# A change to a kernel

A Trainium2 kernel in Tile. Each change is traced through the code before it is run; then its result is given, and at the end why.

## The inputs

From the reference program:

~~~python
D_MODEL = 2048
BATCH = 1
SEQ = 256
DEPTH = 2
N_EVEN = (DEPTH + 1) // 2
N_ODD = DEPTH // 2
D_FF = 4096
GDN_HEADS = 8
GDN_DK = 128
GDN_DV = 128
GDN_QK_W = GDN_HEADS * GDN_DK
GDN_V_W = GDN_HEADS * GDN_DV
CONV_K = 4
CHUNK = 64
POOL_WINDOWS = (2, 4, 8, 16)
POOL_GROUPS = 4
POOL_W = D_MODEL // 2
POOL_GROUP_W = POOL_W // POOL_GROUPS
EVEN_IN = 2 * GDN_QK_W + 2 * GDN_V_W + 2 * GDN_HEADS + POOL_W
EVEN_MIX = GDN_V_W + POOL_W
MLA_HEADS = 16
Q_LORA = 512
KV_LORA = 512
NOPE = 128
ROPE = 64
V_HEAD = 128
QK_HEAD = NOPE + ROPE
ODD_IN = Q_LORA + KV_LORA + ROPE
ROPE_THETA = 10000.0
Q_BLOCK = 128
EPS = 1e-6
kernel_name = 'hybrid_gdn_pool_mla_macaron'
~~~

The reference program's inputs, by name, type and shape:

~~~text
x: float32 [1, 256, 2048]
positions: int32 [1, 256]
ffn1_norm: float32 [2, 2048]
ffn1_w_gate: float32 [2, 2048, 4096]
ffn1_w_up: float32 [2, 2048, 4096]
ffn1_w_down: float32 [2, 4096, 2048]
mix_norm: float32 [2, 2048]
ffn2_norm: float32 [2, 2048]
ffn2_w_gate: float32 [2, 2048, 4096]
ffn2_w_up: float32 [2, 2048, 4096]
ffn2_w_down: float32 [2, 4096, 2048]
hyb_w_in: float32 [1, 2048, 5136]
gdn_conv: float32 [1, 4, 3072]
gdn_a_log: float32 [1, 8]
gdn_dt_bias: float32 [1, 8]
gdn_out_norm: float32 [1, 128]
pool_w: float32 [1, 4, 256, 256]
pool_scale: float32 [1, 1024]
hyb_w_out: float32 [1, 2048, 2048]
mla_w_in: float32 [1, 2048, 1088]
mla_q_norm: float32 [1, 512]
mla_kv_norm: float32 [1, 512]
mla_w_q_up: float32 [1, 512, 3072]
mla_w_kv_up: float32 [1, 512, 4096]
mla_q_head_norm: float32 [1, 192]
mla_k_head_norm: float32 [1, 192]
mla_w_out: float32 [1, 2048, 2048]
~~~

## The kernel

This version passes the check below.

~~~python
from contextlib import ExitStack
import numpy as np
import concourse.bass as bass
import concourse.tile as tile
from concourse import bass_utils, mybir
from concourse._compat import with_exitstack
F32 = mybir.dt.float32
F32R = mybir.dt.float32r
BF16 = mybir.dt.bfloat16
I32 = mybir.dt.int32
AF = mybir.ActivationFunctionType
ALU = mybir.AluOpType
AX = mybir.AxisListType
PSUM = bass.MemoryType.PSUM
P = 128
S = 256
D = 2048
KT = 16
DFF = 4096
NF = 32
EPS = 1e-6
EXTRA = 64
APART = 528
SINGLE = (16, 0)
VALUES = (48, 48)
GH = 8
MH = 16
NEG = -1e30
TWO_PI = 6.283185307179586
C1 = 6.28125
C2 = float(np.float32(1.93500518798828125e-3))
C3 = TWO_PI - C1 - C2
MAGIC = 12582912.0
PI_LO = 3.1415925
CG = ["sgt", "tri", "m16", "m32", "m64", "bd16", "e16", "neg"]
GDN_BANKS = 4, 4
MLA_BANKS = 4, 4
LAG = 1500.0
POOL_ORDER = [6, 7, 4, 5, 2, 3, 0, 1]
LN_EXP = "natural_log_exp_and_others"
SILU = "silu_and_others"
class Chains:
    def __init__(self):
        self.clock = 0.0
        self.live = []
    def spawn(self, gen, after=(), delay=0.0):
        c = dict(gen=gen, wake=self.clock + delay, after=list(after), done=False)
        self.live.append(c)
        return c
    def poll(self):
        for c in list(self.live):
            if c["done"] or c["wake"] > self.clock or not all(a["done"] for a in c["after"]):
                continue
            try:
                r = next(c["gen"])
                if isinstance(r, (list, tuple)):
                    c["after"], c["wake"] = list(r), self.clock
                else:
                    c["after"], c["wake"] = [], self.clock + r
            except StopIteration:
                c["done"] = True
                self.live.remove(c)
    def wait(self, ready):
        while not ready():
            ws = [c["wake"] for c in self.live if all(a["done"] for a in c["after"])]
            self.clock = max(self.clock, min(ws))
            self.poll()
class LateList:
    def __init__(self, get, n):
        self.get, self.n = get, n
    def __len__(self):
        return self.n
    def __getitem__(self, k):
        return self.get(k)
class Builder:
    def __init__(self, ctx, tc, ins, out):
        self.ctx, self.tc, self.nc, self.i, self.out = ctx, tc, tc.nc, ins, out
        self.act_set = None
        self.last_table = None
        pool = lambda name, bufs, **kw: ctx.enter_context(tc.tile_pool(name=name, bufs=bufs, **kw))
        self.cst = pool("cst", 1)
        self.xp = pool("xp", 1)
        self.wp = pool("wp", 4)
        self.tp = pool("tp", 2)
        self.ps = pool("ps", 1, space=PSUM)
        self.n = 0
        self.recent = list(range(8))
        self.ch = Chains()
    def nm(self, s):
        self.n += 1
        return f"{s}_{self.n}"
    def behind(self, inst, earlier):
        dep = mybir.DependencyInfo(mybir.DependencyClass.NoSync, mybir.DependencyReason.DATA)
        self.tc.add_manual_dep(inst.ins, earlier.ins.name, dep, reason="issue order")
    def table(self, which, out, in_, func, **kw):
        nc = self.nc
        if which != self.act_set:
            ld = nc.scalar.preload_act_table_set(which)
            if self.last_table is not None:
                self.behind(ld, self.last_table)
            self.last_table = ld
            self.act_set = which
        a = nc.scalar.activation(out, in_, func, **kw)
        self.behind(a, self.last_table)
        self.last_table = a
        return a
    def banks(self, mm, aux):
        recent = self.recent
        self.bank = {"mm": sorted(range(mm), key=recent.index), "aux": sorted(range(8 - aux, 8), key=recent.index)}
    def psum(self, tag):
        q = self.bank[tag]
        q.append(q.pop(0))
        self.recent.remove(q[-1])
        self.recent.append(q[-1])
        return self.ps.tile([P, 512], F32, tag=f"bank{q[-1]}", name=self.nm(tag))
    def tmp(self, shape, tag, bufs=2, dtype=F32):
        return self.tp.tile(shape, dtype, tag=tag, bufs=bufs, name=self.nm(tag))
    def split_hi_lo(self, dst, src, scale=None):
        nc = self.nc
        if scale is None:
            nc.scalar.copy(dst[:, 0, :], src)
            nc.vector.tensor_tensor(dst[:, 1, :], src, dst[:, 0, :].bitcast(F32), op=ALU.subtract)
        else:
            nc.scalar.activation(dst[:, 0, :], src, AF.Copy, scale=scale)
            nc.vector.scalar_tensor_tensor(
                dst[:, 1, :], src, scale, dst[:, 0, :].bitcast(F32), op0=ALU.mult, op1=ALU.subtract
            )
    def raw_tile(self):
        return self.wp.tile([P, 2048], F32, tag="raw", bufs=3, name=self.nm("raw"))
    def weight_tiles(self):
        return [self.wp.tile([P, 1024 + EXTRA], F32R, tag=tag, bufs=4, name=self.nm(tag)) for tag in ("whi", "wlo")]
    def split(self, hi, lo, src):
        self.last_cast = self.nc.scalar.copy(hi, src)
        self.nc.vector.tensor_tensor(lo, src, hi.bitcast(F32), op=ALU.subtract)
    def piece(self, raw, h, side):
        hi, lo = (t[:, c : c + 1024] for t, c in zip(self.weight_tiles(), side))
        self.split(hi, lo, raw[:, h : h + 1024])
        return hi, lo
    def couple(self, t):
        return t[:, 0 : 2 * APART].rearrange("p (u c) -> p u c", u=2)[:, :, 0:512]
    def both(self, raw, h):
        hi, lo = (self.couple(t) for t in self.weight_tiles())
        self.split(hi, lo, raw[:, h : h + 1024].rearrange("p (u c) -> p u c", u=2))
        return [(hi[:, u, :], lo[:, u, :]) for u in (1, 0)]
    def paired_weights(self, slabs):
        for ap in slabs:
            for c in range(0, ap.shape[1], 2048):
                raw = self.raw_tile()
                self.nc.sync.dma_start(raw, ap[:, c : c + 2048])
                for h in (0, 1024):
                    yield self.both(raw, h)
    def mm(self, out, lhsT, rhs, start=True, stop=True):
        n = int(np.prod(rhs.shape[1:]))
        rate = 4 if rhs.dtype == F32 or (rhs.dtype == F32R and n < 256) else 1
        self.ch.clock += max(n * rate, 64) / 2.4
        return self.nc.tensor.matmul(out, lhsT, rhs, start=start, stop=stop)
    def step(self, ps, ws, act, first, last, turn=False):
        whole = act.rearrange("p a t -> p (a t)")
        def high():
            for o, (hi, lo) in zip(ps, ws):
                self.last_mm = self.mm(o, hi, whole, start=first, stop=last and turn)
        def low():
            for o, (hi, lo) in list(zip(ps, ws))[::-1]:
                self.last_mm = self.mm(o[:, 0:S], lo, act[:, 0, :], start=False, stop=last and not turn)
        for f in ((low, high) if turn else (high, low)):
            f()
    def pair(self, stream, acts, turn=False):
        K = len(acts)
        ps = [self.psum("mm") for _ in range(2)]
        for k in range(K):
            if k % 4 == 0:
                pieces = next(stream)
            c = slice(k % 4 * P, k % 4 * P + P)
            self.ch.wait(lambda: acts[k] is not None)
            last = k == K - 1
            self.step(ps, [(hi[:, c], lo[:, c]) for hi, lo in pieces], acts[k], k == 0, last, turn and last)
            self.ch.poll()
        return ps
    def lone(self, slab, acts):
        raw = self.raw_tile()
        self.nc.sync.dma_start(raw, slab)
        ps = self.psum("mm")
        for k in range(KT):
            if k % 8 == 0:
                hi, lo = self.piece(raw, 128 * k, SINGLE)
            c = slice(k % 8 * P, k % 8 * P + P)
            self.step([ps], [(hi[:, c], lo[:, c])], acts[k], k == 0, k == KT - 1)
            self.ch.poll()
        return ps
    def joined(self, out, ps, R):
        self.nc.scalar.copy(out, ps[:, S : 2 * S])
        self.nc.vector.tensor_tensor(out, ps[:, 0:S], out, op=ALU.add)
        self.nc.vector.tensor_tensor(out, out, R, op=ALU.mult)
    def mm3(self, ps, wh, wl, act, first, last):
        self.mm(ps[:, 0:256], wh, act[:, 0, :], start=first, stop=False)
        self.mm(ps[:, 0:256], wh, act[:, 1, :], start=False, stop=False)
        self.mm(ps[:, 0:256], wl, act[:, 0, :], start=False, stop=last)
    def squares(self, dst, src):
        nc = self.nc
        sq = self.tmp([P, dst.shape[2]], f"sqf{dst.shape[2]}", 2)
        nc.scalar.square(sq, src)
        nc.scalar.square(dst[:, 0, :], src)
        nc.gpsimd.tensor_tensor(dst[:, 1, :], sq, dst[:, 0, :].bitcast(F32), op=ALU.subtract)
    def total(self, out, which, sq):
        self.mm(out, which, sq[:, 0, :], start=True, stop=False)
        self.mm(out, which, sq[:, 1, :], start=False, stop=True)
    def rsqrt(self, out, ss, scale, newton, tag="rs"):
        nc = self.nc
        shp = [out.shape[0], int(np.prod(out.shape[1:]))]
        eps = self.eps[: shp[0], :]
        if not newton:
            self.table(LN_EXP, out, ss, AF.Ln, scale=scale, bias=eps)
            self.table(LN_EXP, out, out, AF.Exp, scale=-0.5)
            return
        ln = self.tmp(shp, tag + "l", 1)
        self.table(LN_EXP, ln, ss, AF.Ln, scale=scale, bias=eps)
        r = self.tmp(shp, tag + "r", 1)
        m = self.tmp(shp, tag + "m", 1)
        self.table(LN_EXP, r, ln, AF.Exp, scale=-0.5)
        nc.vector.tensor_scalar(m, ss, scale, EPS, op0=ALU.mult, op1=ALU.add)
        nc.vector.tensor_tensor(m, m, r, op=ALU.mult)
        nc.vector.tensor_tensor(m, m, r, op=ALU.mult)
        nc.vector.tensor_scalar(m, m, -0.5, 1.5, op0=ALU.mult, op1=ALU.add)
        nc.vector.tensor_tensor(out, r, m, op=ALU.mult)
    def token_major(self, r, out):
        ps = self.psum("aux")
        for t in range(2):
            self.nc.tensor.matmul(ps[:, t : t + 1], r[:, t * P : t * P + P], self.ident[:, 0:1], start=True, stop=True)
        self.nc.vector.tensor_copy(out, ps[:, 0:2])
        return out
    def constants(self, gain):
        nc = self.nc
        self.ca = self.cst.tile([P, 2, P], F32, name="ca")
        self.gains = self.cst.tile([P, 6, KT], F32, name="gains")
        self.eps = self.cst.tile([P, 1], F32, name="eps")
        self.ident, self.ones = self.ca[:, 0, :], self.ca[:, 1, :]
        self.ones_r = self.cst.tile([P, P], F32R, name="ones_r")
        nc.vector.memset(self.eps, EPS)
        nc.scalar.dma_start(self.gains, self.i["gains"])
        self.warm_up()
        self.begin_norm(gain)
        self.x = []
    def warm_up(self):
        z = self.tmp([P, S], "sq")
        self.nc.vector.memset(z, 0.0)
        self.banks(7, 1)
        ps = self.psum("aux")
        for n in range(8):
            self.nc.tensor.matmul(ps[:, 0:S], z[:, 0:P], z, start=n == 0, stop=n == 7)
    def load_rest(self):
        self.nc.sync.dma_start(self.ca, self.i["ca"])
        last = self.last_cast
        self.behind(self.nc.scalar.copy(self.ones_r, self.ones), last)
        for d in range(KT):
            self.feed_squares(d, d < 6, last)
    def begin_norm(self, gain):
        self.gain = gain
        self.xg = [None] * KT
        self.acc = self.tmp([P, S], "acc", 1)
    def feed_parts(self, d):
        t = self.xp.tile([P, 2, S], F32R, tag=f"xg{d}", name=self.nm("xg"))
        self.split_hi_lo(t, self.x[d], self.gains[:, self.gain, d : d + 1])
        self.xg[d] = t
    def feed_squares(self, d, pool, earlier=None):
        nc = self.nc
        eng = nc.gpsimd if pool else nc.vector
        dst = self.acc if d == 0 else self.tmp([P, S], "sq")
        if pool:
            eng.tensor_tensor(dst, self.x[d], self.x[d], op=ALU.mult)
        else:
            a = nc.scalar.square(dst, self.x[d])
            if earlier is not None:
                self.behind(a, earlier)
        if d > 0:
            eng.tensor_tensor(self.acc, self.acc, dst, op=ALU.add)
    def feed_norm(self, d):
        self.feed_parts(d)
        self.feed_squares(d, d < KT - 2)
    def end_norm(self, after):
        ps = self.psum("aux")
        m = self.nc.tensor.matmul(ps[:, :S], self.ones, self.acc, start=True, stop=True)
        self.behind(m, after)
        R = self.tp.tile([P, S], F32, tag="R", bufs=1, name=self.nm("R"))
        self.rsqrt(R, ps[:, :S], 1.0 / D, True)
        return R
    def add_residual(self, d, ps, half):
        x = self.x[d]
        for c in (slice(S, 2 * S), slice(0, S)):
            if half:
                self.nc.vector.scalar_tensor_tensor(x, ps[:, c], 0.5, x, op0=ALU.mult, op1=ALU.add)
            else:
                self.nc.vector.tensor_tensor(x, ps[:, c], x, op=ALU.add)
    def project(self, slabs, acts, half, after):
        st = self.paired_weights([slabs[d] for d in range(KT // 2)])
        for d in range(0, KT, 2):
            for e, ps in enumerate(self.pair(st, acts)):
                self.add_residual(d + e, ps, half)
                after(d + e)
    def ffn(self, wgu, wd, after, start=False):
        nc, tc = self.nc, self.tc
        with tc.tile_pool(name=self.nm("gp"), bufs=1) as gp:
            self.banks(6, 2)
            xg = self.xg
            def opening():
                ps = [[self.psum("mm") for _ in range(2)] for _ in range(2)]
                for c in range(4):
                    x = self.xp.tile([P, 4, S], F32, tag=f"x{c}", name=f"x{c}")
                    self.x += [x[:, k, :] for k in range(4)]
                    raw = self.raw_tile()
                    tiles = [self.weight_tiles() for _ in range(2)]
                    n = 2 if c == 0 else 4
                    for k0 in range(0, 4, n):
                        nc.sync.dma_start(x[:, k0 : k0 + n, :], self.i["x"][:, 4 * c + k0 : 4 * c + k0 + n, :])
                        cols = slice(P * k0, P * (k0 + n))
                        quad = lambda t: t.rearrange("p (u c) -> p u c", u=2)[:, :, cols]
                        for f in range(2):
                            nc.sync.dma_start(quad(raw[:, 1024 * f : 1024 * f + 1024]), quad(wgu[f][:, 1024 * c : 1024 * c + 1024]))
                        for m in range(k0, k0 + n):
                            self.feed_parts(4 * c + m)
                        ws = []
                        for f in range(2):
                            hi, lo = (self.couple(t)[:, :, cols] for t in tiles[f])
                            self.split(hi, lo, quad(raw[:, 1024 * f : 1024 * f + 1024]))
                            ws.append([(hi[:, u, :], lo[:, u, :]) for u in (1, 0)])
                        for m in range(n):
                            d = 4 * c + k0 + m
                            w = slice(P * m, P * m + P)
                            for f in range(2):
                                last = d == KT - 1
                                self.step(ps[f], [(hi[:, w], lo[:, w]) for hi, lo in ws[f]], xg[d], d == 0, last, last and f == 1)
                self.load_rest()
                return ps
            def gated(pg, pu):
                t, u = (gp.tile([P, S], F32, tag=n, bufs=3, name=self.nm(n)) for n in ("t", "u"))
                self.joined(t, pg, R)
                self.table(SILU, t, t, AF.Silu)
                self.joined(u, pu, R)
                nc.vector.tensor_tensor(u, u, t, op=ALU.mult)
                gt = gp.tile([P, 2, S], F32R, name=self.nm("g"))
                self.split_hi_lo(gt, u)
                return gt
            early = opening() if start else []
            st = self.paired_weights([wgu[f] for f in range(len(early), NF)])
            g, R = [], None
            if early:
                R = self.end_norm(self.last_mm)
            for f in range(NF):
                ps = early.pop(0) if early else self.pair(st, xg, R is None)
                if R is None:
                    R = self.end_norm(self.last_mm)
                g.append(gated(*ps))
            self.project(wd, g, True, after)
    def store(self, d):
        self.nc.scalar.dma_start(self.out[:, d, :], self.x[d])
def gdn(b, after):
    nc, tc, i, ch, mm = b.nc, b.tc, b.i, b.ch, b.mm
    tt = nc.vector.tensor_tensor
    stt = nc.vector.scalar_tensor_tensor
    ts_ = nc.vector.tensor_scalar
    blk = [slice(0, P), slice(P, 2 * P)]
    flat = lambda t: t.rearrange("p a s -> p (a s)")
    with tc.tile_pool(name="ga", bufs=1) as ga, tc.tile_pool(name="gd", bufs=1) as gp:
        b.banks(*GDN_BANKS)
        grid = ["nx", "y"] + [f"h{k}" for k in range(4, 8)] + [f"U{k}" for k in range(4)]
        tl = lambda shape, tag, bufs=1, dtype=F32: (ga if tag in grid else gp).tile(
            shape, dtype, tag=tag, bufs=bufs, name=b.nm(tag))
        par = tl([P, 144], "par")
        nc.scalar.dma_start(par, i["gpar"])
        cw = par[:, 0:96].rearrange("p (c k) -> p c k", k=4)
        alog, dtb = par[:, 96:112], par[:, 112:128]
        onorm, pscale = par[:, 128:129], par[:, 129:137]
        raw = tl([P, KT, 16], "cb", 2)
        nc.scalar.dma_start(raw, i["wab"])
        wab = tl([P, KT, 2, 16], "h7", 1, F32R)
        nc.scalar.copy(wab[:, :, 0, :], raw)
        tt(wab[:, :, 1, :], raw, wab[:, :, 0, :].bitcast(F32), op=ALU.subtract)
        cg = tl([P, len(CG), P], "cg")
        nc.scalar.dma_start(cg, i["cg"])
        C = {n: cg[:, k, :] for k, n in enumerate(CG)}
        mask2 = tl([P, 2, P], "mask2", 1, BF16)
        for t in range(2):
            nc.scalar.copy(mask2[:, t, :], C["neg"])
        identb = tl([P, P], "identb", 1, BF16)
        nc.scalar.copy(identb, b.ident)
        xg = b.xg
        st = b.paired_weights([i["wgi"][u] for u in range(20)])
        R = None
        def units():
            nonlocal R
            ps = b.pair(st, xg, R is None)
            if R is None:
                R = b.end_norm(b.last_mm)
            return ps
        def conv(cts):
            cb = tl([P, 2, 260], "cb", 2)
            y = tl([P, 2, S], "y", 4)
            for u, (ct, ps) in enumerate(zip(cts, units())):
                nc.gpsimd.memset(cb[:, u, 0:3], 0.0)
                b.joined(cb[:, u, 3:259], ps, R)
                nc.scalar.activation(y[:, u, :], cb[:, u, 0:S], AF.Copy, scale=cw[:, ct, 0:1])
                for j in range(1, 4):
                    stt(y[:, u, :], cb[:, u, j : j + S], cw[:, ct, j : j + 1], y[:, u, :], op0=ALU.mult, op1=ALU.add)
            return y
        sm = lambda tag: tl([P, 2, 8], tag)
        ab, na, e1, u1, l1 = (tl([P, 2, 16], n) for n in ("ab", "na", "e1", "u1", "l1"))
        g, beta, nbeta, ea = (sm(n) for n in ("g", "beta", "nbeta", "ea"))
        eab = tl([P, 16], "eab")
        eAs, neB = tl([P, 8], "eAs"), tl([P, 8], "neB")
        eA = eab[:, 0:8]
        def gates():
            pab = b.psum("aux")
            for k in range(KT):
                mm(pab[0:32, :], flat(wab[:, k]), flat(xg[k]), start=k == 0, stop=k == KT - 1)
            sab = tl([32, 512], "dec", 2)
            nc.vector.tensor_copy(sab, pab[0:32, :])
            yield 2 * LAG
            Rt = b.token_major(R, tl([P, 2], "Rt"))
            ps = b.psum("aux")
            for t in range(2):
                c = slice(16 * t, 16 * t + 16)
                for a in range(2):
                    mm(ps[:, c], sab[:, S * a + P * t : S * a + P * t + P], C["e16"][0:32, 0:16], start=a == 0, stop=a == 1)
            for t in range(2):
                ts_(ab[:, t, :], ps[:, 16 * t : 16 * t + 16], Rt[:, t : t + 1], None, op0=ALU.mult)
            tt(ab[:, :, 0:8], ab[:, :, 0:8], dtb.rearrange("p (t h) -> p t h", t=2), op=ALU.add)
            ts_(na, ab, -1.0, None, op0=ALU.mult)
            tt(na, na, ab, op=ALU.min)
            b.table(LN_EXP, e1, na, AF.Exp)
            ts_(u1, e1, 1.0, None, op0=ALU.add)
            b.table(LN_EXP, l1, u1, AF.Ln)
            b.table(LN_EXP, ea, alog.rearrange("p (t h) -> p t h", t=2), AF.Exp)
            ts_(u1, u1, -1.0, None, op0=ALU.add)
            tt(u1, e1, u1, op=ALU.subtract)
            tt(l1, l1, u1, op=ALU.add)
            ts_(u1, ab, 0.0, None, op0=ALU.max)
            tt(u1, u1, l1, op=ALU.add)
            stt(g, u1[:, :, 0:8], -1.0, ea, op0=ALU.mult, op1=ALU.mult)
            ts_(na, ab, 0.0, None, op0=ALU.min)
            tt(na, na, l1, op=ALU.subtract)
            b.table(LN_EXP, beta, na[:, :, 8:16], AF.Exp)
            ts_(nbeta, beta, -1.0, None, op0=ALU.mult)
            yield 6 * LAG
            ps = b.psum("aux")
            mm(ps[:, 0:8], C["sgt"], g[:, 0, :])
            mm(ps[:, 8:16], C["tri"], g[:, 1, :])
            b.table(LN_EXP, eab, ps[:, 0:16], AF.Exp)
            ts_(eAs, eA, P ** -0.5, None, op0=ALU.mult)
            ts_(neB, eab[:, 8:16], -1.0, None, op0=ALU.mult)
        at, s21 = [None] * GH, [None] * GH
        nX = tl([P, 16, P], "nx")
        dec = [None] * GH
        def decay(h):
            tg = tl([P, 2, P], "tg", 2)
            for t in range(2):
                nc.scalar.activation(tg[:, t, :], C["tri"], AF.Copy, scale=g[:, t, h : h + 1])
            yield LAG
            ps = b.psum("aux")
            mm(ps[:, 0:S], C["sgt"], flat(tg), start=True, stop=False)
            mm(ps[:, 0:S], identb, flat(mask2), start=False, stop=True)
            mm(ps[:, S : S + P], b.ones, tg[:, 1, :])
            d = tl([P, 4, P], "dec", 2)[:, 0:3, :]
            b.table(LN_EXP, flat(d), ps[:, 0 : 3 * P], AF.Exp)
            dec[h] = d
        def keys(h, y):
            sqs = [tl([P, 2, S], "sq", 2, F32R), tl([P, 2, S], f"U{h % 4}", 1, F32R)]
            for u in range(2):
                b.squares(sqs[u], y[:, u, :])
            yield 3 * LAG
            ps = b.psum("aux")
            for u in range(2):
                b.total(ps[:, S * u : S * u + S], b.ones_r, sqs[u])
            rs = tl([P, 2, S], f"h{4 + h % 3}")
            b.rsqrt(flat(rs), ps, 1.0, False)
            tt(flat(y), flat(y), flat(rs), op=ALU.mult)
            dc = ch.spawn(decay(h), after=[gate_chain])
            yield [dc]
            yield 2 * LAG
            k, d = y[:, 1, :], dec[h]
            p0 = b.psum("aux")
            mm(p0, k[:, blk[0]], flat(y))
            p1 = b.psum("aux")
            mm(p1[:, 0:S].rearrange("p (a j) -> p a j", a=2), k[:, blk[1]], y[:, :, blk[1]])
            a = tl([P, 3, P], f"at{h}")
            hb = 2 * h
            stt(nX[:, hb, :], p0[:, 2 * P : 3 * P], nbeta[:, 0, h : h + 1], d[:, 0, :], op0=ALU.mult, op1=ALU.mult)
            stt(a[:, 0, :], p0[:, 0:P], P ** -0.5, d[:, 0, :], op0=ALU.mult, op1=ALU.mult)
            stt(a[:, 1, :], p0[:, P : 2 * P], eAs[:, h : h + 1], d[:, 2, :], op0=ALU.mult, op1=ALU.mult)
            s = tl([P, P], f"s21{h}")
            nc.scalar.activation(s, p0[:, 3 * P : 4 * P], AF.Copy, scale=eA[:, h : h + 1])
            stt(nX[:, hb + 1, :], p1[:, P : 2 * P], nbeta[:, 1, h : h + 1], d[:, 1, :], op0=ALU.mult, op1=ALU.mult)
            stt(a[:, 2, :], p1[:, 0:P], P ** -0.5, d[:, 1, :], op0=ALU.mult, op1=ALU.mult)
            at[h], s21[h] = a, s
        gate_chain = None
        key_chains = []
        for p in range(GH // 2):
            ys = []
            for h in (2 * p, 2 * p + 1):
                ch.wait(lambda: len(key_chains) < 4 or key_chains[h - 4]["done"])
                ys.append(conv((h, GH + h)))
                if gate_chain is None:
                    gate_chain = ch.spawn(gates())
            for y in ys:
                b.table(SILU, flat(y), flat(y), AF.Silu)
            ch.wait(lambda: all(c["done"] for c in key_chains))
            for y, h in zip(ys, (2 * p, 2 * p + 1)):
                key_chains.append(ch.spawn(keys(h, y), delay=3 * LAG))
        T, U = [None] * 4, [None] * 4
        sel = []
        def base():
            raw = b.raw_tile()
            nc.sync.dma_start(raw, flat(i["sel"]))
            for k in range(4):
                t = tl([P, 4, P], "y", 4, F32R)
                nc.scalar.copy(flat(t), raw[:, 512 * k : 512 * k + 512])
                sel.append(t)
            xd = tl([P, 16, 16], "cb", 2)
            for d in range(8):
                r = slice(16 * d, 16 * d + 16)
                nc.sync.dma_start(xd[r, :, :], nX[r, :, r])
            U16 = tl([P, 16, 16], "cb", 2)
            nc.vector.tensor_copy(U16, C["e16"][:, None, 0:16].to_broadcast([P, 16, 16]))
            xs = tl([P, 2, S], "dec", 2, F32R)
            b.split_hi_lo(xs, flat(xd))
            yield 8 * LAG
            for r in range(15):
                ps = b.psum("aux")
                b.total(ps[:, 0:256], sel[r // 4][:, r % 4, :], xs)
                xr = ps[:, 0:256].rearrange("p (a j) -> p a j", j=16)[:, :, r + 1 : 16]
                tm = tl([P, 16, 16], "tg", 2)
                tt(tm[:, :, r + 1 : 16], xr, U16[:, :, r : r + 1].to_broadcast([P, 16, 15 - r]), op=ALU.mult)
                tt(U16[:, :, r + 1 : 16], U16[:, :, r + 1 : 16], tm[:, :, r + 1 : 16], op=ALU.add)
                yield LAG
            for k in range(4):
                T[k] = tl([P, 4, P], f"h{4 + k}")
                U[k] = tl([P, 4, P], f"U{k}")
                for a in range(4):
                    tt(U[k][:, a, :].rearrange("p (d j) -> p d j", j=16),
                       U16[:, 4 * k + a : 4 * k + a + 1, :].to_broadcast([P, 8, 16]),
                       C["bd16"].rearrange("p (d j) -> p d j", j=16), op=ALU.mult)
                yield LAG
        def transposed(dst, src):
            ps = b.psum("aux")
            for a in range(4):
                nc.tensor.transpose(ps[:, a * P : a * P + P], src[:, a, :], b.ident)
                ch.clock += P / 2.4
            nc.scalar.copy(flat(dst), ps)
        def doubling(k):
            zz = tl([P, 4, P], "y", 4)
            yield LAG * (k + 1)
            transposed(T[k], U[k])
            for lvl in ("m16", "m32", "m64"):
                yield 2 * LAG
                ps = b.psum("aux")
                for a in range(4):
                    mm(ps[:, a * P : a * P + P], nX[:, 4 * k + a, :], T[k][:, a, :])
                tt(zz, ps.rearrange("p (a j) -> p a j", a=4), C[lvl][:, None, :].to_broadcast([P, 4, P]), op=ALU.mult)
                yield 2 * LAG
                ps = b.psum("aux")
                for a in range(4):
                    mm(ps[:, a * P : a * P + P], zz[:, a, :], U[k][:, a, :])
                tt(flat(U[k]), ps, flat(U[k]), op=ALU.add)
                if lvl != "m64":
                    yield 2 * LAG
                    transposed(T[k], U[k])
        bc = ch.spawn(base(), after=key_chains)
        doubles = [ch.spawn(doubling(k), after=[bc]) for k in range(4)]
        z = []
        for h in range(0, GH, 2):
            for e, ps in enumerate(units()):
                t = tl([P, 272], f"z{h + e}")[:, 0:S]
                b.joined(t, ps, R)
                z.append(t)
        for h in range(GH):
            b.table(SILU, z[h], z[h], AF.Silu)
        o = [None] * GH
        def head(h, v):
            pt = b.psum("aux")
            for t in range(2):
                nc.tensor.transpose(pt[:, t * P : t * P + P], v[:, blk[t]], b.ident)
                ch.clock += P / 2.4
            vb = tl([P, 2, P], "vb", 2)
            nc.scalar.copy(flat(vb), pt[:, 0:S])
            yield LAG
            hb = 2 * h
            u_ = [U[hb // 4][:, hb % 4 + t, :] for t in range(2)]
            uu = tl([P, 3, P], "uu", 2)
            ps = b.psum("aux")
            mm(ps[:, 0:P], u_[0], vb[:, 0, :])
            nc.scalar.activation(uu[:, 0, :], ps[:, 0:P], AF.Copy, scale=beta[:, 0, h : h + 1])
            yield LAG
            ps = b.psum("aux")
            mm(ps[:, 0:P], s21[h], uu[:, 0, :])
            stt(uu[:, 2, :], ps[:, 0:P], neB[:, h : h + 1], vb[:, 1, :], op0=ALU.mult, op1=ALU.add)
            yield LAG
            ps = b.psum("aux")
            mm(ps[:, 0:P], u_[1], uu[:, 2, :])
            nc.scalar.activation(uu[:, 1, :], ps[:, 0:P], AF.Copy, scale=beta[:, 1, h : h + 1])
            yield LAG
            po = b.psum("aux")
            mm(po[:, 0:S], uu[:, 0, :], flat(at[h][:, 0:2, :]), start=True, stop=False)
            mm(po[:, P:S], uu[:, 1, :], at[h][:, 2, :], start=False, stop=True)
            sq = tl([P, 2, S], "osq", 2, F32R)
            b.squares(sq, po[:, 0:S])
            og = tl([P, S], "og", 2)
            tt(og, po[:, 0:S], z[h], op=ALU.mult)
            yield LAG
            pq = b.psum("aux")
            b.total(pq[:, 0:S], b.ones_r, sq)
            rs = tl([P, S], "dif", 2)
            b.rsqrt(rs, pq[:, 0:S], 1.0 / P, False)
            stt(og, og, onorm, rs, op0=ALU.mult, op1=ALU.mult)
            t = oa[:, h] if h < 4 else tl([P, 2, S], f"h{h}", 1, F32R)
            b.split_hi_lo(t, og)
            o[h] = t
        ch.wait(lambda: all(c["done"] for c in doubles))
        oa = tl([P, 4, 2, S], "nx", 1, F32R)
        heads = []
        for p in range(GH // 2):
            y = conv((2 * GH + 2 * p, 2 * GH + 2 * p + 1))
            b.table(SILU, flat(y), flat(y), AF.Silu)
            for e in range(2):
                prev = heads[-2:-1]
                heads.append(ch.spawn(head(2 * p + e, y[:, e, :]), after=prev, delay=4 * LAG))
        cnt = tl([P, 4, 16], "cnt")
        nc.scalar.dma_start(cnt, i["cnt"])
        nu = 0
        def wpool():
            raw = b.raw_tile()
            nc.sync.dma_start(raw, i["wpool"])
            for h in (0, 1024):
                yield b.piece(raw, h, SINGLE)
        pw = wpool()
        pt = [None] * GH
        def pooled(gi, df, whi, wlo):
            for n in range(2):
                ps = b.psum("aux")
                for k in range(2):
                    c = ((3 - gi) % 2 * 4 + n * 2 + k) * P
                    b.mm3(ps, whi[:, c : c + P], wlo[:, c : c + P], df[k], k == 0, k == 1)
                c = 2 * gi + n
                t = tl([P, 2, S], "y", 4, F32R) if c < 4 else tl([P, 2, S], f"U{(c - 4) ^ 2}", 1, F32R)
                b.split_hi_lo(t, ps[:, 0:S], pscale[:, c : c + 1])
                pt[POOL_ORDER.index(c)] = t
            yield 0
        pools = []
        for gi in (3, 2, 1, 0):
            df = []
            for n, ps in enumerate(units()):
                ch.wait(lambda: heads[n]["done"] and (len(pools) < 2 or pools[-2]["done"]))
                u = tl([P, 272], f"z{nu % 2}")
                nu += 1
                nc.gpsimd.memset(u[:, 0:16], 0.0)
                b.joined(u[:, 16:272], ps, R)
                cur, w = u, 1
                while w < 2 << gi:
                    nx = tl([P, 520], "cb", 2)[:, 0:272]
                    c0 = 2 * w - 1
                    tt(nx[:, c0:272], cur[:, c0:272], cur[:, c0 - w : 272 - w], op=ALU.add)
                    cur, w = nx, 2 * w
                dif = tl([P, S], "dif", 2)
                stt(dif, cur[:, 16:272], 1.0 / w, u[:, 16:272], op0=ALU.mult, op1=ALU.subtract)
                tt(dif[:, 0:16], cur[:, 16:32], cnt[:, gi, :], op=ALU.mult)
                tt(dif[:, 0:16], dif[:, 0:16], u[:, 16:32], op=ALU.subtract)
                dt = tl([P, 2, S], "sq" if n else "dec", 2, F32R)
                b.split_hi_lo(dt, dif)
                df.append(dt)
            if gi in (3, 1):
                whi, wlo = next(pw)
            ch.wait(lambda: all(c["done"] for c in (heads if gi < 3 else heads[0:4])))
            pools.append(ch.spawn(pooled(gi, df, whi, wlo), delay=5 * LAG))
        acts = LateList(lambda k: o[k] if k < GH else pt[k - GH], 2 * GH)
        b.project(i["wgo"], acts, False, after)
def mla(b, after):
    nc, tc, i, ch, mm = b.nc, b.tc, b.i, b.ch, b.mm
    tt = nc.vector.tensor_tensor
    stt = nc.vector.scalar_tensor_tensor
    ts_ = nc.vector.tensor_scalar
    blk = [slice(0, P), slice(P, 2 * P)]
    flat = lambda t: t.rearrange("p a s -> p (a s)")
    scale = 192 ** -0.5
    with tc.tile_pool(name="ma", bufs=1) as ga, tc.tile_pool(name="ml", bufs=1) as gp:
        b.banks(*MLA_BANKS)
        grid = [f"o{k}" for k in range(MH)] + [f"{t}{k}" for t in ("kv", "q") for k in range(4)]
        tl = lambda shape, tag, bufs=1, dtype=F32: (ga if tag in grid else gp).tile(
            shape, dtype, tag=tag, bufs=bufs, name=b.nm(tag))
        turn = {}
        def slot(name, first, count):
            k = turn[name] = (turn.get(name, -1) + 1) % count
            return b.xp.tile([P, 2, S], F32, tag=f"xg{first + k}", name=b.nm(name))
        T_, SQ, RS = ("t", 8), ("sq", 6), ("rs", 7)
        par = tl([P, 16], "par")
        nc.scalar.dma_start(par, i["mpar"])
        qg, kvg = par[:, 0:4], par[:, 4:8]
        qhn, qhp, khn, khp, inv = (par[:, c : c + 1] for c in range(8, 13))
        cm = tl([P, 2, P], "cm")
        nc.scalar.dma_start(cm, i["cm"][:, 0:2, :])
        swap = cm[:, 1, :]
        bd64 = tl([P, P], "bd64", 1, F32R)
        nc.scalar.copy(bd64, cm[:, 0, :])
        mf = tl([P, S], *T_)
        nc.scalar.dma_start(mf[:, 0:P], i["cm"][:, 2, :])
        maskq = tl([P, P], "maskq", 1, BF16)
        nc.scalar.copy(maskq, mf[:, 0:P])
        identb = tl([P, P], "identb", 1, BF16)
        nc.scalar.copy(identb, b.ident)
        xg = b.xg
        st = b.paired_weights([i["wmi"][u] for u in range(4)])
        R = None
        cos = sin = None
        def units():
            nonlocal R
            pss = b.pair(st, xg, R is None)
            if R is None:
                R = b.end_norm(b.last_mm)
            return [scaled(ps, R) for ps in pss]
        def scaled(ps, r):
            t = tl([P, S], *T_)
            b.joined(t, ps, r)
            return t
        def rotary():
            nonlocal cos, sin
            pos = tl([P, S], *T_, I32)
            nc.scalar.dma_start(pos, i["pos"])
            ang = tl([P, S], *RS)
            nc.vector.tensor_copy(ang, pos)
            ts_(ang, ang, inv, None, op0=ALU.mult)
            trig = []
            for off in (0.25, 0.0):
                k = tl([P, S], *RS)
                r = tl([P, S], f"trig{len(trig)}")
                ts_(k, ang, 1.0 / TWO_PI, off, op0=ALU.mult, op1=ALU.add)
                ts_(k, k, MAGIC, None, op0=ALU.add)
                ts_(k, k, MAGIC, None, op0=ALU.subtract)
                stt(r, k, -C1, ang, op0=ALU.mult, op1=ALU.add)
                stt(r, k, -C2, r, op0=ALU.mult, op1=ALU.add)
                stt(r, k, -C3, r, op0=ALU.mult, op1=ALU.add)
                ts_(r, r, off * TWO_PI, PI_LO, op0=ALU.add, op1=ALU.min)
                ts_(r, r, -PI_LO, None, op0=ALU.max)
                trig.append(r)
            for r in trig:
                b.table(SILU, r, r, AF.Sin)
            cos, sin = trig
        lat = {}
        sums = {}
        def latent(tag, n, t, gain):
            sq = tl([P, 2, S], *SQ, F32R)
            b.squares(sq, t)
            o = tl([P, 2, S], f"{tag}{n}", 1, F32R)
            b.split_hi_lo(o, t, gain[:, n : n + 1])
            lat.setdefault(tag, []).append(o)
            yield 4 * LAG
            if n == 0:
                sums[tag] = b.psum("aux")
            for a in range(2):
                mm(sums[tag][:, 0:S], b.ones_r, sq[:, a, :], start=n == 0 and a == 0, stop=n == 3 and a == 1)
            if n == 3:
                r = tl([P, S], f"r{tag}")
                b.rsqrt(r, sums[tag][:, 0:S], 1.0 / 512, True)
                if tag == "kv":
                    yield 6 * LAG
                    lat["kvt"] = b.token_major(r, tl([P, 2], "rt"))
                lat["r" + tag] = r
        def head_norm(t, width, gain, out, rope=None):
            sq = tl([P, 2, S], *SQ, F32R)
            b.squares(sq, t)
            yield 3 * LAG
            ps = b.psum("aux")
            b.total(ps[:, 0:S], b.ones_r if width == P else bd64, sq)
            rs = tl([P, S], *RS)
            b.rsqrt(rs, ps[:, 0:S], 1.0 / width, False)
            if rope is None:
                stt(out, t, gain, rs, op0=ALU.mult, op1=ALU.mult)
                yield 3 * LAG
                return
            stt(t, t, gain, rs, op0=ALU.mult, op1=ALU.mult)
            yield 3 * LAG
            ps = b.psum("aux")
            mm(ps[:, 0:S], swap, t)
            w = tl([P, S], *RS)
            tt(out, t, cos, op=ALU.mult)
            tt(w, ps[:, 0:S], sin, op=ALU.mult)
            tt(out, out, w, op=ALU.add)
            yield 2 * LAG
        for tag, gain in (("kv", kvg), ("q", qg)):
            for n in (0, 2):
                for e, t in enumerate(units()):
                    ch.spawn(latent(tag, n + e, t, gain), delay=LAG)
                if tag == "kv" and n == 0:
                    rotary()
        kp = tl([P, S], "kp")
        kpc = ch.spawn(head_norm(scaled(b.lone(i["wmk"], xg), R), 64, khp, kp, True), delay=LAG)
        o = [None] * MH
        def chunks():
            for g in range(4):
                for c, kinds in ((0, "kv"), (2048, "qr"), (4096, "kv"), (6144, "q")):
                    raw = b.raw_tile()
                    n = 1024 * len(kinds)
                    nc.sync.dma_start(raw[:, 0:n], i["wup"][g][:, c : c + n])
                    for h, kind in enumerate(kinds):
                        yield b.piece(raw, 1024 * h, VALUES) if kind == "v" else b.both(raw, 1024 * h)
        cks = chunks()
        def project(tag):
            ws = next(cks)
            pss = [b.psum("mm") for _ in range(2)]
            for k in range(4):
                c = slice(k * P, k * P + P)
                b.step(pss, [(hi[:, c], lo[:, c]) for hi, lo in ws], lat[tag][k], k == 0, k == 3)
                ch.poll()
            ch.wait(lambda: "r" + tag in lat)
            return [scaled(ps, lat["r" + tag]) for ps in pss]
        def attend(n, q, k, pe, v):
            e = n % 2
            pr = slice(64 * e, 64 * e + 64)
            ps = b.psum("aux")
            mm(ps[:, 0:P], q[:, blk[0]], k[:, blk[0]], start=True, stop=False)
            mm(ps[:, 0:P], pe[pr, blk[0]], kp[pr, blk[0]], start=False, stop=False)
            mm(ps[:, 0:P], identb, maskq, start=False, stop=True)
            mm(ps[:, P : 3 * P], q[:, blk[1]], k, start=True, stop=False)
            mm(ps[:, P : 3 * P], pe[pr, blk[1]], kp[pr, :], start=False, stop=False)
            mm(ps[:, 2 * P : 3 * P], identb, maskq, start=False, stop=True)
            mx = tl([P, 2], "mx", 4)
            nc.vector.tensor_reduce(mx[:, 0:1], ps[:, 0:P], axis=AX.X, op=ALU.max)
            nc.vector.tensor_reduce(mx[:, 1:2], ps[:, P : 3 * P], axis=AX.X, op=ALU.max)
            ts_(mx, mx, -scale, None, op0=ALU.mult)
            pp = slot("pp", 9, 4).rearrange("p a (c j) -> p (a c) j", j=P)
            sm = tl([P, 2], "sm", 4)
            b.table(LN_EXP, pp[:, 0, :], ps[:, 0:P], AF.Exp, scale=scale, bias=mx[:, 0:1], accum_out=sm[:, 0:1])
            b.table(LN_EXP, flat(pp[:, 1:3, :]), ps[:, P : 3 * P], AF.Exp, scale=scale,
                    bias=mx[:, 1:2], accum_out=sm[:, 1:2])
            nc.vector.reciprocal(sm, sm)
            ts_(pp[:, 0, :], pp[:, 0, :], sm[:, 0:1], None, op0=ALU.mult)
            ts_(pp[:, 1:3, :], pp[:, 1:3, :], sm[:, 1:2], None, op0=ALU.mult)
            yield 5 * LAG
            pt = b.psum("aux")
            for a in range(3):
                nc.tensor.transpose(pt[:, a * P : a * P + P], pp[:, a, :], b.ident)
                ch.clock += P / 2.4
            px = slot("px", 13, 3).rearrange("p a (c j) -> p (a c) j", j=P)
            nc.scalar.copy(flat(px[:, 0:3, :]), pt[:, 0:384])
            yield 1.5 * LAG
            po = b.psum("aux")
            c = slice(P * e, P * e + P)
            mm(po[:, 0:S], v[:, 0, c], flat(px[:, 0:2, :]), start=True, stop=False)
            mm(po[:, P:S], v[:, 1, c], px[:, 2, :], start=False, stop=True)
            t = tl([P, 2, S], f"o{n}", 1, F32R)
            b.split_hi_lo(t, po[:, 0:S])
            o[n] = t
        heads = []
        norms = []
        for p in range(MH // 2):
            if p >= 3:
                ch.wait(lambda: heads[2 * p - 5]["done"])
            cs = [kpc]
            kn = slot("kn", 0, 3)
            for e, t in enumerate(project("kv")):
                cs.append(ch.spawn(head_norm(t, P, khn, kn[:, e, :]), after=norms[-4:-3], delay=LAG))
                norms.append(cs[-1])
            pv = b.psum("mm")
            hi, lo = next(cks)
            for a in range(2):
                for k in range(4):
                    x, c, w = lat["kv"][k], slice(S * a, S * a + S), slice(S * k, S * k + S)
                    mm(pv[:, c], x[:, 0, blk[a]], hi[:, w], start=k == 0, stop=False)
                    mm(pv[:, c], x[:, 0, blk[a]], lo[:, w], start=False, stop=False)
                    mm(pv[:, c], x[:, 1, blk[a]], hi[:, w], start=False, stop=k == 3)
                    ch.poll()
            v = slot("v", 3, 3)
            ch.wait(lambda: "kvt" in lat)
            for a in range(2):
                nc.scalar.activation(v[:, a, :], pv[:, S * a : S * a + S], AF.Copy, scale=lat["kvt"][:, a : a + 1])
            qn = slot("qn", 6, 3)
            for e, t in enumerate(project("q")):
                cs.append(ch.spawn(head_norm(t, P, qhn, qn[:, e, :]), after=norms[-4:-3], delay=LAG))
                norms.append(cs[-1])
            if p % 2 == 0:
                rots = project("q")
            qp = tl([P, S], "qp", 3)
            cs.append(ch.spawn(head_norm(rots[p % 2], 64, qhp, qp, True), after=norms[-4:-3], delay=LAG))
            norms.append(cs[-1])
            for e in range(2):
                heads.append(ch.spawn(attend(2 * p + e, qn[:, e, :], kn[:, e, :], qp, v), after=cs + heads[-3:-2]))
        acts = LateList(lambda k: o[k], MH)
        b.project(i["wmo"], acts, False, after)
def layers(b):
    i = b.i
    b.constants(0)
    for l in range(2):
        def after_norm(n):
            def f(d):
                if d == 0:
                    b.begin_norm(n)
                b.feed_norm(d)
            return f
        b.ffn(i["w1gu"][l], i["w1d"][l], after_norm(3 * l + 1), l == 0)
        (gdn if l == 0 else mla)(b, after_norm(3 * l + 2))
        b.ffn(i["w2gu"][l], i["w2d"][l], after_norm(3) if l == 0 else b.store)
@with_exitstack
def program(ctx, tc, ins, out):
    layers(Builder(ctx, tc, ins, out))
def slabs(w):
    K, N = w.shape
    return w.reshape(K // P, P, N // P, P).transpose(2, 1, 0, 3).reshape(N // P, P, K)
def couples(u):
    n, _, K = u.shape
    return u.reshape(n // 2, 2, P, K // 512, 512)[:, ::-1].transpose(0, 2, 3, 1, 4).reshape(n // 2, P, 2 * K)
def columns(v, n):
    return v.reshape(n, P).T
def constants():
    p, j = np.arange(P)[:, None], np.arange(P)[None, :]
    f = lambda m: m.astype(np.float32)
    lvl = lambda s: f((p // (2 * s) == j // (2 * s)) & ((p // s) % 2 == 1) & ((j // s) % 2 == 0))
    neg = lambda m: np.where(m, np.float32(NEG), np.float32(0))
    ca = np.stack([f(p == j), np.ones((P, P), np.float32)], 1)
    cg = np.stack([f(p > j), f(p <= j), lvl(16), lvl(32), lvl(64), f(p // 16 == j // 16), f(p % 16 == j),
                   neg(j < p)], 1)
    sel = np.stack([f(p == 16 * (j // 16) + r) for r in range(16)], 1)
    t = np.arange(16)
    cnt = np.stack([1.0 / np.minimum(t + 1, 2 << k) for k in range(4)]).astype(np.float32)
    cnt = np.broadcast_to(cnt[None], (P, 4, 16))
    swap = f((p % 64 >= 32) & (j == p - 32)) * -1 + f((p % 64 < 32) & (j == p + 32))
    cm = np.stack([f(p // 64 == j // 64), swap, neg(j > p)], 1)
    inv = (10000.0 ** (-np.arange(0, 64, 2) / 64)).astype(np.float32)
    return ca, cg, sel, cnt, cm, inv
def prepare(a):
    n = {}
    ca, cg, sel, cnt, cm, inv = constants()
    n.update(ca=ca, cg=cg, sel=sel, cnt=cnt, cm=cm)
    n["x"] = a["x"][0].reshape(S, KT, P).transpose(2, 1, 0)
    g = [columns(a[k][l], KT) for l in range(2) for k in ("ffn1_norm", "mix_norm", "ffn2_norm")]
    n["gains"] = np.stack(g, 1)
    for f in ("1", "2"):
        gate, up = ([slabs(a[f"ffn{f}_w_{k}"][l]) for l in range(2)] for k in ("gate", "up"))
        both = [np.stack([g, u], 1).reshape(2 * NF, P, D) for g, u in zip(gate, up)]
        n[f"w{f}gu"] = np.stack([couples(w) for w in both])
        n[f"w{f}d"] = np.stack([couples(slabs(a[f"ffn{f}_w_down"][l])) for l in range(2)])
    w = a["hyb_w_in"][0]
    u = slabs(np.concatenate([w[:, :4096], w[:, 4112:]], 1))
    qk = np.stack([u[8 * c + h] for h in range(GH) for c in range(2)])
    n["wgi"] = couples(np.concatenate([qk, u[24:32], u[16:24], u[32:40][[6, 7, 4, 5, 2, 3, 0, 1]]], 0))
    n["wab"] = w[:, 4096:4112].reshape(KT, P, 16).transpose(1, 0, 2)
    gpar = np.zeros((P, 144), np.float32)
    gpar[:, 0:96] = a["gdn_conv"][0].reshape(4, 24, P).transpose(2, 1, 0).reshape(P, 96)
    gpar[:, 96:112] = np.tile(a["gdn_a_log"][0], 2)[None]
    gpar[:, 112:128] = np.tile(a["gdn_dt_bias"][0], 2)[None]
    gpar[:, 128] = a["gdn_out_norm"][0]
    gpar[:, 129:137] = columns(a["pool_scale"][0], 8)
    n["gpar"] = gpar
    pw = a["pool_w"][0].reshape(4, 2, P, 2, P)[::-1]
    n["wpool"] = pw.transpose(2, 0, 3, 1, 4).reshape(P, 2048)
    w = a["hyb_w_out"][0]
    n["wgo"] = couples(slabs(np.concatenate([w[:1024]] + [w[1024 + P * c : 1152 + P * c] for c in POOL_ORDER], 0)))
    w = a["mla_w_in"][0]
    u = slabs(np.concatenate([w[:, 512:1024], w[:, :512], w[:, 1024:1088], w[:, 1024:1088]], 1))
    n["wmi"], n["wmk"] = couples(u[:8]), u[8]
    wq = a["mla_w_q_up"][0].reshape(4, P, MH, 192)
    wk = a["mla_w_kv_up"][0].reshape(4, P, MH, 256)
    per = lambda m: m.transpose(1, 0, 2).reshape(P, -1)
    up = []
    for h in range(0, MH, 4):
        for p in (h, h + 2):
            up += [per(wk[:, :, p + e, :P]) for e in (1, 0)]
            up += [per(wk[:, :, p : p + 2, P:].reshape(4, P, S))]
            up += [per(wq[:, :, p + e, :P]) for e in (1, 0)]
            if p == h:
                up += [per(wq[:, :, q : q + 2, P:].reshape(4, P, P)) for q in (h + 2, h)]
    n["wup"] = np.concatenate(up, 1).reshape(P, 4, -1).transpose(1, 0, 2)
    n["wmo"] = couples(slabs(a["mla_w_out"][0]))
    n["pos"] = np.broadcast_to(a["positions"].reshape(1, S), (P, S))
    mpar = np.zeros((P, 16), np.float32)
    mpar[:, 0:4] = columns(a["mla_q_norm"][0], 4)
    mpar[:, 4:8] = columns(a["mla_kv_norm"][0], 4)
    for c, k in ((8, "mla_q_head_norm"), (10, "mla_k_head_norm")):
        mpar[:, c] = a[k][0][:P]
        mpar[:, c + 1] = np.tile(a[k][0][P:], 2)
    mpar[:, 12] = np.tile(inv, 4)
    n["mpar"] = mpar
    return {k: np.ascontiguousarray(v) for k, v in n.items()}
def kernel(**inputs):
    import concourse.bacc as bacc
    from concourse.bass_utils import run_bass_kernel_spmd
    arrays = prepare({k: np.asarray(v) for k, v in inputs.items()})
    nc = bacc.Bacc("TRN2", target_bir_lowering=False, num_devices=1)
    ins = {k: nc.dram_tensor(f"in_{k}", v.shape, mybir.dt.from_np(v.dtype), kind="ExternalInput").ap()
           for k, v in arrays.items()}
    out = nc.dram_tensor("out", (P, KT, S), F32, kind="ExternalOutput").ap()
    with tile.TileContext(nc) as tc:
        program(tc, ins, out)
    r = run_bass_kernel_spmd(nc, [{f"in_{k}": v for k, v in arrays.items()}], core_ids=[0])
    y = r.results[0]["out"]
    return np.ascontiguousarray(y.transpose(2, 1, 0).reshape(1, S, D))
~~~

## The check

Each version is built for the chip and then run in the instruction-level simulator with its race detector on. The run must end, and the outputs must be finite and agree with the reference within bounds. A version can fail by a data race, a semaphore race, a deadlock, NaN or inf, wrong values, a read of memory that it has not written, or a refusal by the build. The simulator fills memory that was never written with NaN and refuses most reads of bytes that still belong to an earlier tile. Tile gives a tile its slot at its first write; tiles of one tag take their slots in the order in which the code first writes them, while other ready work may be reordered; a deadlock over slots is found when the kernel is built.

## Change 1, to the kernel above

~~~diff
--- before.py
+++ after.py
@@ -164,7 +164,7 @@
                 self.last_mm = self.mm(o[:, 0:S], lo, act[:, 0, :], start=False, stop=last and not turn)
         for f in ((low, high) if turn else (high, low)):
             f()
-    def pair(self, stream, acts, turn=False):
+    def pair(self, stream, acts, turn=None, then=None):
         K = len(acts)
         ps = [self.psum("mm") for _ in range(2)]
         for k in range(K):
@@ -173,7 +173,9 @@
             c = slice(k % 4 * P, k % 4 * P + P)
             self.ch.wait(lambda: acts[k] is not None)
             last = k == K - 1
-            self.step(ps, [(hi[:, c], lo[:, c]) for hi, lo in pieces], acts[k], k == 0, last, turn and last)
+            self.step(ps, [(hi[:, c], lo[:, c]) for hi, lo in pieces], acts[k], k == 0, last, k == turn)
+            if k == turn and then is not None:
+                then()
             self.ch.poll()
         return ps
     def lone(self, slab, acts):
@@ -252,7 +254,7 @@
         last = self.last_cast
         self.behind(self.nc.scalar.copy(self.ones_r, self.ones), last)
         for d in range(KT):
-            self.feed_squares(d, d < 6, last)
+            self.feed_squares(d, False, last)
     def begin_norm(self, gain):
         self.gain = gain
         self.xg = [None] * KT
@@ -327,7 +329,7 @@
                             w = slice(P * m, P * m + P)
                             for f in range(2):
                                 last = d == KT - 1
-                                self.step(ps[f], [(hi[:, w], lo[:, w]) for hi, lo in ws[f]], xg[d], d == 0, last, last and f == 1)
+                                self.step(ps[f], [(hi[:, w], lo[:, w]) for hi, lo in ws[f]], xg[d], d == 0, last)
                 self.load_rest()
                 return ps
             def gated(pg, pu):
@@ -342,13 +344,16 @@
             early = opening() if start else []
             st = self.paired_weights([wgu[f] for f in range(len(early), NF)])
             g, R = [], None
-            if early:
-                R = self.end_norm(self.last_mm)
+            pss = early
             for f in range(NF):
-                ps = early.pop(0) if early else self.pair(st, xg, R is None)
-                if R is None:
-                    R = self.end_norm(self.last_mm)
-                g.append(gated(*ps))
+                if f >= len(pss):
+                    def then():
+                        nonlocal R
+                        R = self.end_norm(self.last_mm)
+                    turn = None if R is not None else KT // 2 - 1 if early else KT - 1
+                    pss = pss + [self.pair(st, xg, turn, then)]
+                for ps in pss[len(g) :] if R is not None else []:
+                    g.append(gated(*ps))
             self.project(wd, g, True, after)
     def store(self, d):
         self.nc.scalar.dma_start(self.out[:, d, :], self.x[d])
@@ -387,7 +392,7 @@
         R = None
         def units():
             nonlocal R
-            ps = b.pair(st, xg, R is None)
+            ps = b.pair(st, xg, KT - 1 if R is None else None)
             if R is None:
                 R = b.end_norm(b.last_mm)
             return ps
@@ -709,7 +714,7 @@
         cos = sin = None
         def units():
             nonlocal R
-            pss = b.pair(st, xg, R is None)
+            pss = b.pair(st, xg, KT - 1 if R is None else None)
             if R is None:
                 R = b.end_norm(b.last_mm)
             return [scaled(ps, R) for ps in pss]
~~~

### Trace

1. Hunks in order.
 - `pair`: `turn` becomes a k index with default None, and `then` is called after the step with `k == turn`.
 - `load_rest`: all 16 `feed_squares` calls take the scalar/vector path (`acc`, tag `sq`).
 - `opening`: the last step of f == 1 loses its turned order (PSUM stop flags, matmul order).
 - `ffn`: `pss` replaces `early.pop(0)`, `end_norm` moves into `then`, and `gated` is delayed until R exists (mm banks 0..5, aux banks, tags `t`, `u`, `R`).
 - `gdn` and `mla` `units`: the boolean becomes `KT - 1` or None.

2. Does every caller still pass a sensible `turn`? `project` calls `self.pair(st, acts)`, so turn is None and `k == None` is never true. `gdn` and `mla` pass 15 on the first unit and None afterwards. No caller passes a Boolean, which would have matched k = 0 or k = 1. Both mixers leave `then` at None and call `b.end_norm(b.last_mm)` after the pair. The arguments agree.

3. PSUM flags with turn = 15: `step` gets `first` False, `last` True, turn True. `low` runs first with stop = `last and not turn` = False, then `high` with stop = True. With turn None at k = 15, `high` has stop False and `low` stop True. With turn = 7 and K = 16, `last` is False, so both orders carry stop False. `low` running before `high` at k = 7 adds to columns 0:256, whose bits were set by the k = 0 `high` with start=True over all 512 columns. The Trainium skill's PSUM page states that a matmul without `first_mm` adds where the bit is set. The sums keep every term.

4. Opening without the turn: f = 1 at d = 15 now runs `high` with stop False, then `low` with stop True, as f = 0 always did. At d = 0, `high` still precedes `low`, with start=True on each bank. Columns 256:512 receive their last value in `high`. The skill page says `last_mm` has no observable effect on the data, so those columns are complete.

5. Squares: for d = 0, `dst = self.acc` and `nc.scalar.square(dst, ...)` writes it before any add. For d = 1, a `sq` slot gets the square from scalar, and vector runs `acc = acc + dst`. d = 2 takes the other slot, d = 3 waits for d = 1's add, and d = 15 ends the chain. Could the first `sq` slot still hold `z`? `z` was read by eight warm-up matmuls issued earlier, and its release depends on them. Operands are F32 in SBUF, legal for scalar and vector. The edge `self.behind(a, earlier)` points to `last_cast`, a scalar copy created earlier, so it points backwards only. Values are x² either way, and the skill page puts square in the 1-ULP budget. No disagreement arises here.

6. Loop in `ffn` with start=True. `early` has two entries, `pss = early`, and the stream starts at unit 2.
 - f = 0: `0 >= 2` is false; R is None, so nothing is gated. f = 1: the same.
 - f = 2: `2 >= 2`; R is None and `early` is non-empty, so turn = 16 // 2 - 1 = 7. Is `early` emptied as the old pop did? `pss = pss + [...]` makes a new list, so `early` stays at length 2. After the pair, R is set and `pss[0:]` gates units 0, 1, 2.
 - f = 3: `3 >= 3`, turn None; the new entry is at index 3 and `pss[3:]` gates it.
 - f = 31: the stream's last unit, `pss[31:]`, and g reaches 32. Stream units 2..31 number 30, matching 30 pairs.
 The slice is evaluated before `g.append`, so growth of g does not disturb it.

7. Loop with start=False: `pss` is []; f = 0 gives turn 15, `then` sets R, and unit 0 is gated. From f = 1 turn is None. `then` declares `nonlocal R`, and `g, R = [], None` binds R in `ffn`; `gated` reads the same cell. R is non-None before every `gated` call.

8. Do three ungated units fit in banks? `banks(6, 2)` with the recent order after warm-up 0..6,7 gives mm = 0..5 and aux = [6, 7]. Opening takes 0, 1 for f = 0 and 2, 3 for f = 1; f = 2 takes 4, 5. `end_norm` takes bank 6. Nothing is reused before the gating code. The f = 3 pair takes 0 and 1, whose readers `joined(t, pg, R)` and `joined(u, pu, R)` for unit 0 are written just before. All six banks are full while R is pending, which is the tightest point. Does R wait on a seventh bank? It needs only bank 6, so no cycle forms.

9. The norm matmul: `then` runs after `step` at k = 7, when `last_mm` is the second `high` matmul. `self.behind(m, after)` orders m behind it on TensorE. m reads `self.ones` from `ca`, loaded in `load_rest`, and `acc` after its fifteen adds. Those depend on scalar squares behind `last_cast`, which precedes the f = 2 stream. Nothing in that chain waits for k = 8 or later. Could the k = 8..15 weights block it? Their `whi`/`wlo` slots (4 each) free as k = 0..7 matmuls finish, and the casts need neither R nor m. No ring closes.

10. Slots after R: tags `t` and `u` have three buffers and three units are gated in a row; `tmp` `rsl`, `rsr`, `rsm` are single and used once here. `table` keeps program order Ln, Exp, then Silu behind `last_table`. `self.acc` is reallocated only in `begin_norm` during the down projection, after m has read it. `xg{d}` tiles are also rewritten only then.

11. Weighing: the riskiest new access is the reuse of banks 0 and 1 by unit 3 after delayed gating; it is closed by `for ps in pss[len(g) :] if R is not None else []` emitting the readers before the next `pair`. The deferred R is closed by turn = 7 being inside the 16 trips of the first pair. No step leaves a fault, so the forecast is that the version passes.

Verdict before the run: it passes the check (chance of passing: 94 in 100).

### Result

The version passed the check.

## Why change 1 passed

A near version read memory that it had not written, or went out of bounds:

~~~text
RuntimeError: Attempt to read data for psum tensor mm_2936_18482 (id: 449) accessed memory that's potentially conflicting with
  - mm_2879_18141 (line 115, id: 444)
~~~

From that version to this one:

~~~diff
--- before.py
+++ after.py
@@ -351,7 +351,7 @@
                         nonlocal R
                         R = self.end_norm(self.last_mm)
-                    turn = None if R else KT // 2 - 1 if early else KT - 1
+                    turn = None if R is not None else KT // 2 - 1 if early else KT - 1
                     pss = pss + [self.pair(st, xg, turn, then)]
-                for ps in pss[len(g) :] if R else []:
+                for ps in pss[len(g) :] if R is not None else []:
                     g.append(gated(*ps))
             self.project(wd, g, True, after)
@@ -715,5 +715,5 @@
         def units():
             nonlocal R
-            pss = b.pair(st, xg, R is None)
+            pss = b.pair(st, xg, KT - 1 if R is None else None)
             if R is None:
                 R = b.end_norm(b.last_mm)
~~~

The easiest place to break is the new test `k == turn` in `pair`, because Python counts False as 0 and True as 1. The near version left `b.pair(st, xg, R is None)` in the `units` of `mla`. Its first pair passes True and turns at k = 1, where the accumulators are already open. Every later pair passes False, so `k == turn` holds at k = 0. `low` then runs before `high`, and its matmuls have `start=False` on newly taken `mm` banks.

An accumulating matmul reads its destination, which still holds an earlier tile. That matches the message: a read of psum tensor `mm_2936_18482` conflicts with `mm_2879_18141`. The message names no matmul, so the exact pair of instructions is likely, not shown.

In this version `KT - 1 if R is None else None` gives 15 once and None afterwards. `k == None` never holds, so k = 0 always runs `high` first with `start=True` over all 512 columns. The deciding rule comes from the code and the message. The Trainium skill's PSUM page adds that a group whose first matmul lacks `first_mm` accumulates onto old data where the bit is set. By that page, the later `high` at k = 0 would clear the bits and overwrite, losing the `low` term (not run).

On a chip. No chip run of this version is shown, and a pass in the simulator leaves that open.

The trace in hindsight. The forecast was right. Step 2 decided it: it listed the callers and noted that a Boolean "would have matched k = 0 or k = 1", which is the near version's fault in `mla`. Recounted: six mm banks for three ungated units, 30 streamed pairs in the first `ffn`, fifteen adds into `acc`, and `turn` = 7 for the deferred norm. One detail of step 9 is false: with four `whi`/`wlo` slots taken in order, the k = 8..15 pieces of the f = 2 pair take the two slots of each tag that the last opening chunk (c = 3) held, so they free as that chunk's matmuls finish, not as the k = 0..7 matmuls do. Its conclusion that no ring closes still holds, since neither waits for R or m. The pass settles the doubts about deferred R, bank reuse by unit 3 and the wholly scalar/vector squares, for the simulator only. Step 11 ranked bank reuse as the riskiest access, while the near run's failure came through the argument checked in step 2.

To carry over. When a Boolean flag parameter becomes an index compared with `==`, check every call site for a leftover Boolean: False selects trip 0, where turning the order puts a `start=False` matmul ahead of the one that opens the PSUM group.
